# A change to a kernel

A Trainium2 kernel in Tile. Each change is traced through the code before it is run; then its result is given, and at the end why.

## The inputs

From the reference program:

~~~python
D_MODEL = 1024
BATCH = 1
SEQ = 256
DEPTH = 2
GRID_W = 64
CTX_LEN = 256
ATT_HEADS = 8
ATT_KV_HEADS = 2
ATT_HEAD_DIM = 64
ATT_GROUP = ATT_HEADS // ATT_KV_HEADS
WINDOW = 128
ATT_BLOCK = 128
ATT_SPAN = ATT_BLOCK + 2 * WINDOW
ROPE_THETA = 10000.0
ML_HEADS = 4
ML_QK_DIM = 64
ML_V_DIM = 128
ML_CHUNK = 64
ML_CONV = 5
GATE_CAP = 15.0
ATT_WIDTH = ATT_HEADS * ATT_HEAD_DIM
ATT_KV_WIDTH = ATT_KV_HEADS * ATT_HEAD_DIM
ML_QK_WIDTH = ML_HEADS * ML_QK_DIM
ML_WIDTH = ML_HEADS * ML_V_DIM
ML_GATES = 4 * ML_HEADS
MIX_WIDTH = ATT_WIDTH + ML_WIDTH
SPLIT_SIZES = (ATT_WIDTH, ATT_KV_WIDTH, ATT_KV_WIDTH, ML_QK_WIDTH, ML_QK_WIDTH, ML_WIDTH, ML_WIDTH, ML_GATES)
IN_WIDTH = ATT_WIDTH + 2 * ATT_KV_WIDTH + 2 * ML_QK_WIDTH + 2 * ML_WIDTH + ML_GATES
FFN_DIM = 2816
N_EXPERTS = 8
TOP_K = 2
EPS = 1e-6
HEAD_DIM = 64
N_MIX_HEADS = D_MODEL // HEAD_DIM
CONV_WIDTH = D_MODEL // 4
CONV_GROUPS = CONV_WIDTH // HEAD_DIM
RET_HEADS = (N_MIX_HEADS - CONV_GROUPS) // 2
def setup_inputs(seed=0):
    out = dict(first_inputs(seed))
    for name, value in second_inputs(seed + 1).items():
        if name != "x":
            out[name + "_2"] = value
    return out
def setup_inputs(seed=0):
    import zlib
    import numpy as np
    out = dict(_drawn_inputs(seed))
    spreads = {}
    factors = {'norm1_g': 3.488,
     'norm2_g': 3.143,
     'conv_b': 7.092,
     'attn_sink': 8.0,
     'g_att': 5.706,
     'g_ml': 7.583,
     'b_router': 8.0,
     'rel_bias_2': 5.198}
    for name, (base, spread) in spreads.items():
        noise = np.random.default_rng([zlib.crc32(name.encode()), seed]).standard_normal(out[name].shape)
        drawn = base * np.exp(spread * noise) if base else spread * noise
        out[name] = jnp.asarray(drawn.astype(out[name].dtype))
    for name, factor in factors.items():
        out[name] = (out[name] * factor).astype(out[name].dtype)
    return out
~~~

## The kernel

This version passes the check below. Parts that the changes do not touch are left out, as marked.

~~~python
from contextlib import ExitStack, contextmanager
import numpy as np
import concourse.bass as bass
import concourse.tile as tile
from concourse import mybir
from concourse.bass import ds
from concourse._compat import with_exitstack
F32 = mybir.dt.float32
F32R = mybir.dt.float32r
BF = mybir.dt.bfloat16
I32 = mybir.dt.int32
U32 = mybir.dt.uint32
AF = mybir.ActivationFunctionType
ALU = mybir.AluOpType
AX = mybir.AxisListType.X
PSUM = bass.MemoryType.PSUM
D = 1024
KC = 8
S = 256
T = 512
FF = 2816
NFC = FF // 128
# ... lines 23 to 32 stand in the diff
            ("ln1_g_2", 16), ("ln1_b_2", 16), ("ln2_g_2", 16), ("ln2_b_2", 16),
            ("conv_w_2", 12), ("ffn_conv_w_2", 132)]
VEC = {}
_o = 0
for _n, _r in VEC_ROWS:
    VEC[_n] = _o
    _o += _r
NV = _o
CBLOB = {}
_o = 0
for _n, _w in [("ident", 128), ("UO", 256), ("OL", 256), ("MF", 256), ("MB", 256), ("rope_p", 128),
               ("rope_c", 256), ("rope_s", 256), ("iota", 128)]:
    CBLOB[_n] = (_o, _w)
    _o += _w
# ... lines 47 to 55 left out
def constants():
# ... lines 57 to 71 left out
    P = np.zeros((128, 128), f)
    for m in range(128):
        b, d = divmod(m, 32)
        if d < 16:
            P[b * 32 + d + 16, m] = -1
        else:
            P[b * 32 + d - 16, m] = 1
    put("rope_p", P)
# ... lines 80 to 93 left out
    P = np.zeros((128, 128), f)
    for m in range(128):
        b, d = divmod(m, 64)
        if d < 32:
            P[b * 64 + d + 32, m] = -1
        else:
            P[b * 64 + d - 32, m] = 1
    put2("rot_p", P)
# ... lines 102 to 128 left out
def piece_list(name):
    if name == "w_mod":
        return [(0, 8, [(c * 256, 256)]) for c in range(24)]
    if name == "w_in":
# ... lines 133 to 136 left out
    if name in ("w_out", "w_out_2"):
# ... lines 138 to 140 left out
    if name == "ffn_w2":
        return [(k0, n, [(c * 256, 256)]) for k0, n in ((0, 8), (8, 8), (16, 6)) for c in range(4)]
    if name == "exp_w13":
        return [(k0, 4, [(c * 256, 256), (FF + c * 256, 256)]) for c in range(11) for k0 in (0, 4)]
# ... lines 145 to 158 left out
    if name == "w_down_2":
        return [(k0, n, [(c * 256, 256)]) for c in range(4) for k0, n in ((0, 8), (8, 8), (16, 6))]
    raise KeyError(name)
def piece_offsets(name):
    out, o = [], 0
    for k0, n, cols in piece_list(name):
        w = n * sum(c[1] for c in cols)
        out.append((o, n, w // n))
        o += 128 * w
    return out, o
def lay(name, w):
    parts = []
    for k0, n, cols in piece_list(name):
        rows = w[k0 * 128:(k0 + n) * 128].reshape(n, 128, -1)
        p = np.concatenate([rows[:, :, c:c + m] for c, m in cols], 2) if len(cols) > 1 else \
            rows[:, :, cols[0][0]:cols[0][0] + cols[0][1]]
# ... lines 175 to 187 stand in the diff
    dram = ctx.enter_context(tc.tile_pool(name="dr", bufs=1, space=bass.MemoryType.DRAM))
    NB = {"A": 2, "S": 3, "T": 2, "P": 1}
    turn = [0]
    def bank(tag="A"):
        return ps.tile([128, 512], F32, name="bk" + tag, tag=tag, bufs=NB[tag])
    def bank2():
        turn[0] += 1
        return bank("ASS"[turn[0] % 3])
    xT = cst.tile([128, KC, T], F32, name="xT")
    vec = cst.tile([128, NV], F32, name="vec")
    cb = cst.tile([128, NCB], F32, name="cb")
    nc.scalar.dma_start(vec, A["vecs"])
    nc.scalar.dma_start(cb[:, :NC1], A["consts"][:, :NC1])
    def C(n, lo=0, hi=None):
        o, w = CBLOB[n]
        return cb[:, o + lo:o + (w if hi is None else hi)]
    def vcol(n, j, k=1):
        return vec[:, VEC[n] + j:VEC[n] + j + k]
    ident = C("ident")
    ones = C("UO", 128)
# ... lines 208 to 215 stand in the diff
        which = 1 if kind == "raw" else 2
        turn = seq[kind] % sum(r[which] for r in rings)
        seq[kind] += 1
        for r in rings:
            if turn < r[which]:
                return r[0].tile([128, 2048 if kind == "raw" else 1024], dt, name=kind, tag=kind, bufs=r[which])
            turn -= r[which]
    def load(name, i, layer=None):
        offs, tot = piece_offsets(name)
        o, n, w = offs[i]
        src = A[name]
        raw = slot("raw", F32)
        base = o + (layer or 0) * tot
        nc.sync.dma_start(raw[:, :n * w], bass.AP(tensor=src.tensor, offset=src.offset + base,
# ... lines 230 to 253 left out
    def mm3(o, wh, wl, xh, xl, start, stop):
        PE.matmul(o, wh, xh, start=start, stop=False)
        PE.matmul(o, wh, xl, start=False, stop=False)
        PE.matmul(o, wl, xh, start=False, stop=stop)
    def mm3t(o, th, tl, wh, wl, start, stop):
        PE.matmul(o, th, wh, start=start, stop=False)
        PE.matmul(o, th, wl, start=False, stop=False)
        PE.matmul(o, tl, wh, start=False, stop=stop)
    def hilo(hi, lo, src, scale=None):
# ... lines 263 to 292 left out
    def mod_piece(l, i, whole=False, prompt=True):
        got = []
        def products():
            p = bank()
            if whole:
                raw, n, w = got
                for kc in range(KC):
                    PE.matmul(p[0:2, :256], condT[:, :, kc], raw[:, kc * w:(kc + 1) * w], start=kc == 0, stop=kc == KC - 1)
                m, sm = 2, ident[0:2, 0:2]
            else:
                wh, wl = got
                for kc in range(KC):
                    PE.matmul(p[0:4, :256], cond4[:, kc, :], wh[kc], start=kc == 0, stop=False)
                    PE.matmul(p[0:4, :256], cond4[:, kc, :], wl[kc], start=False, stop=kc == KC - 1)
# ... lines 307 to 322 left out
    def fill(n, whole=False, prompt=True):
        for j in range(min(n, len(todo))):
            for f in mod_piece(*todo.pop(0), whole, prompt)[1:]:
                f()
    def mod_scale(l, which, g):
        turn_mods()
        a = cst.tile([128, KC, 2], F32, name=f"A{l}{which}")
# ... lines 330 to 333 left out
    def rstd_of(o, p, eps):
        t = rows("sq", o.shape[-1])
        a = SC.activation(o, p, AF.Abs_reciprocal_sqrt, bias=small[:, eps:eps + 1])
        V.scalar_tensor_tensor(t, p, EPS[eps], o, op0=ALU.add, op1=ALU.mult)
        V.scalar_tensor_tensor(t, t, -0.5, o, op0=ALU.mult, op1=ALU.mult)
        return a, V.scalar_tensor_tensor(o, t, 1.5, o, op0=ALU.add, op1=ALU.mult)
    def early_table(src):
        SC.activation(small[:, 4:5], src[:, 0:1], AF.Abs_reciprocal_sqrt, bias=small[:, 0:1])
# ... lines 342 to 354 left out
    def adaln(N, a=None, b=None, full=None, idle=False):
        xa, seen, P, acc = [], [], [], []
        def chunk(c):
# ... lines 358 to 360 left out
            SC.activation(sq, xT[:, c, :N], AF.Square, scale=1.0 / 32.0)
            if idle:
                if not seen:
                    P.append(bank("T")[:, :N])
                PE.matmul(P[0], ones, sq, start=not seen, stop=len(seen) == KC - 1)
# ... lines 366 to 373 left out
            if len(seen) == KC - 1:
                P.append(bank("T")[:, :N])
                PE.matmul(P[0], ones, acc[0], start=True, stop=False)
            elif len(seen) == KC:
                PE.matmul(P[0], ones, sq, start=False, stop=True)
            for s, h in halves(N) if a is not None else []:
                SC.activation(xa[c][:, h], xT[:, c, h], AF.Copy, scale=a[:, c, s:s + 1])
        def factor():
            r = rows("rstd", N)
            rstd_of(r, P[0], 0)
# ... lines 384 to 400 left out
    def residual(l, c, p, N, j):
        for s in range(N // S):
            V.scalar_tensor_tensor(xT[:, c, s * S:(s + 1) * S], p[:, s * S:(s + 1) * S], mod[l][:, j + c, s:s + 1],
                                   xT[:, c, s * S:(s + 1) * S], op0=ALU.mult, op1=ALU.add)
    def gemm_fm(wh, wl, j, hi, lo, t0, N, p=None, start=True, stop=True, k0=0):
        if p is None:
            p = bank()[:, :N]
        n = len(wh)
        for kc in range(n):
            mm3(p, wh[kc][:, j * 128:(j + 1) * 128], wl[kc][:, j * 128:(j + 1) * 128],
                hi[k0 + kc][:, t0:t0 + N], lo[k0 + kc][:, t0:t0 + N], start and kc == 0, stop and kc == n - 1)
        return p
# ... lines 413 to 435 left out
    def token_mixing(l, last, hi, lo, after):
        NX = S if last else T
        mx = cur["b"]
        if True:
# ... lines 440 to 442 left out
            GP.dma_start(bg, bass.AP(tensor=A["b_gates"].tensor, offset=A["b_gates"].offset + 16 * l, ap=[[0, 128], [1, 16]]))
            snk = mx.tile([128, 8], F32, name="snk")
            GP.dma_start(snk, bass.AP(tensor=A["attn_sink"].tensor, offset=A["attn_sink"].offset + 8 * l, ap=[[0, 128], [1, 8]]))
            vm = mx.tile([128, 4, 4, 129], F32, name="vm")
            V.memset(vm[:, :, :, 128:129], 1.0)
            cin = [mx.tile([128, 2, 260], F32, name=f"cin{i}") for i in range(2)]
            for t in cin:
                V.memset(t[:, :, 0:2], 0.0)
                V.memset(t[:, :, 258:260], 0.0)
            qk = big("qk", (4, 2, S), F32)
            att = big("att", (4, 512), F32)
            hml = big("hml", (4, 512), F32)
            Kt = big("Kt")
            K1 = [Kt[:, g, :] for g in range(2)]
# ... lines 457 to 463 stand in the diff
            w = pieces(0, 1)
            pv = [bank(t)[:, :328] for t in "SSSP"]
            for kc in range(KC):
                for t in range(4):
                    mm3t(pv[t], hi[kc][:, t * 128:(t + 1) * 128], lo[kc][:, t * 128:(t + 1) * 128],
                         w[0][kc], w[1][kc], kc == 0, kc == KC - 1)
            for t in range(4):
                SC.copy(vtok[:, t, :], pv[t][:, :128])
                V.tensor_add(gsm[:, t, :], pv[t][:, 128:144], bg)
                SC.copy(vm[:, t, 0, 0:128], pv[t][:, 144:272])
                SC.copy(vm[:, t, 1, 0:56], pv[t][:, 272:328])
            IG = mx.tile([128, 4, 2, 4], F32, name="IG")
            LF = mx.tile([128, 4, 2, 4], F32, name="LF")
            AC = mx.tile([128, 4, 2, 4], F32, name="AC")
# ... lines 478 to 530 left out
            def mlstm_head(st, h):
# ... lines 532 to 567 left out
                def sums():
                    for t in range(2):
# ... lines 570 to 588 left out
                        hh = hml[:, 2 * st + t, h * 128:(h + 1) * 128]
# ... lines 590 to 598 left out
            def attend(g, qt, st):
                NK = 512 if st == 0 else 256
                k0 = 0 if st == 0 else 256
# ... lines 602 to 606 left out
                def unit(t, i):
                    hold = {}
                    u = 4 * t + i
                    def scores():
                        sp = bank("S")
                        q = qt[:, i, st * 256 + t * 128:st * 256 + t * 128 + 128]
                        PE.matmul(sp[:, :NK], q, K1[g][:, k0:k0 + NK], start=True, stop=False)
                        PE.matmul(sp[:, :NK], q, K2[g][:, k0:k0 + NK], start=False, stop=st == 1)
# ... lines 615 to 620 left out
                        P = hold["P"] = t2k("P")
                        SC.activation(P[:, :NK], sp[:, :NK], AF.Exp, bias=nm[:, u:u + 1], accum_out=den[:, u:u + 1])
                    def turned():
                        pt = bank("T")
                        for k in range(nk):
                            PE.transpose(pt[:, k * 128:(k + 1) * 128], hold["P"][:, k * 128:(k + 1) * 128], ident)
                        PT = hold["PT"] = t2k("PT")
                        (SC.copy if g or i % 2 else V.tensor_copy)(PT[:, :NK], pt[:, :NK])
                    def sums():
                        if not po:
                            po.append(bank("P"))
                        for k in range(nk):
                            PE.matmul(po[0][:, u * 64:(u + 1) * 64], hold["PT"][:, k * 128:(k + 1) * 128],
                                      vtok[:, (k0 // 128) + k, g * 64:(g + 1) * 64], start=k == 0, stop=k == nk - 1)
# ... lines 635 to 642 left out
                        for t in range(2):
                            V.tensor_mul(att[:, 2 * st + t, g * 256:(g + 1) * 256].rearrange("p (i e) -> p i e", e=64),
# ... lines 645 to 648 left out
            def values(t, w):
                p = bank()[:, :328]
                for kc in range(KC):
                    mm3t(p, hi[kc][:, t * 128:(t + 1) * 128], lo[kc][:, t * 128:(t + 1) * 128],
                         w[0][kc], w[1][kc], kc == 0, kc == KC - 1)
                SC.copy(vm[:, t, 1, 56:128], p[:, :72])
                SC.copy(vm[:, t, 2:4, 0:128], p[:, 72:].rearrange("p (h d) -> p h d", d=128))
            def queries(qt, j, w):
                p = gemm_fm(*w, j, hi, lo, 0, NX)
# ... lines 658 to 666 left out
            def out_gates(i, j, w):
                p = gemm_fm(*w, j, hi, lo, 0, NX)
# ... lines 669 to 678 left out
            def state():
                ktk = bank()
                for c in range(2):
                    for t in range(2):
                        PE.transpose(ktk[:, t * 256 + c * 128:t * 256 + c * 128 + 128], qk[:, 2 + c, 1, t * 128:(t + 1) * 128], ident)
                kw = [t2k("kw").rearrange("p (t e) -> p t e", t=2) for _ in range(2)]
                for d in range(2):
                    for t in range(2):
                        V.tensor_mul(kw[d][:, t, :].rearrange("p (h e) -> p h e", h=4),
                                     ktk[:, t * 256:(t + 1) * 256].rearrange("p (h e) -> p h e", h=4),
                                     WK[:, t, 4 * d:4 * d + 4][:, :, None].to_broadcast([128, 4, 64]))
                for c in range(2):
                    p = bank("T")
                    for s in range(2):
                        h = 2 * c + s
                        for d in range(2):
                            for t in range(2):
# ... lines 696 to 702 stand in the diff
            wh, wl = piece("w_in", 5, l)
            p = gemm_fm(wh, wl, 0, hi, lo, 0, T)
            kf = t2k("kf")
            SC.copy(kf, p)
            rope(kf[:, :S], kf[:, :S])
            for g in range(2):
                b = slice(64 * g, 64 * g + 64)
                o = slice(64 - 64 * g, 128 - 64 * g)
                SC.copy(K1[g][b, :], kf[b, :])
                V.tensor_sub(K2[g][b, :], kf[b, :], K1[g][b, :].bitcast(F32))
                SC.copy(K1[g][o, :], kf[b, :])
                V.tensor_sub(K2[g][o, :], kf[b, :], K1[g][b, :].bitcast(F32))
            def job(ids, fs, cost):
# ... lines 716 to 722 stand in the diff
                f()
            w = pieces(7)
            for j in range(2):
                conv_chunk(j, gemm_fm(*w, j, hi, lo, 0, NX), (0,) if last else (0, 1))
            gates()
            units = [u for st in sts for u in attend(0, Q[0], st)]
            jv = job((2, 3), [lambda w, t=t: values(t, w) for t in range(4)], 1.4)
            Q[1] = big("qst")
            jq = job((8,), [lambda w, j=j: queries(Q[1], j, w) for j in range(2)], NX // 256)
            mods = [mod_piece(*todo.pop(0)) for _ in range(FE[l])]
            run(units, [jv] + mods[0:3] + [jq] + mods[3:6])
            mods = mods[6:]
            mh, ml = act_pair()
            def finish(st, ml_part):
                tt = slice(2 * st, 2 * st + 2)
                cols = slice(st * S, st * S + S)
                def norms():
                    if not ml_part:
                        for t in range(2 * st, 2 * st + 2):
                            jk = t2k("jka")
                            SC.activation(jk, att[:, t, :], AF.Square, scale=float(512 ** -0.5), accum_out=ssa[:, t:t + 1])
                    x = ssm if ml_part else ssa
                    SC.activation(x[:, tt], x[:, tt], AF.Sqrt, bias=eps6)
                    V.reciprocal(x[:, tt], x[:, tt])
                    for t in range(2 * st, 2 * st + 2):
                        if not ml_part:
                            V.tensor_scalar(att[:, t, :], att[:, t, :], ssa[:, t:t + 1], None, op0=ALU.mult)
                        else:
                            V.tensor_mul(hml[:, t, :].rearrange("p (h d) -> p h d", h=4),
                                         hml[:, t, :].rearrange("p (h d) -> p h d", h=4),
                                         ssm[:, t, :][:, :, None].to_broadcast([128, 4, 128]))
                def turn(c):
                    p = bank("T")
                    for t in range(2):
                        src = att if c < 4 else hml
                        PE.transpose(p[:, t * 128:(t + 1) * 128], src[:, 2 * st + t, (c % 4) * 128:(c % 4 + 1) * 128], ident)
                    if c < 4:
                        z, g = p[:, :S], vcol("g_att", 4 * l + c)
                    else:
                        z, g = t1k("zz"), gh[:, 4 * l + c - 4:4 * l + c - 3]
                        V.scalar_tensor_tensor(z, om[:, c - 4, cols], 1.0, p[:, :S], op0=ALU.add, op1=ALU.mult)
                    SC.activation(mh[c][:, cols], z, AF.Copy, scale=g)
# ... lines 765 to 771 stand in the diff
            units, early, late = [], [], []
            for i, st in enumerate(sts):
                for k in range(8):
                    units += uh[4 * i + k:4 * i + k + 1] if k < 4 else []
                    units += ua[8 * i + k:8 * i + k + 1]
                    if k == 1:
                        units += early
                    if k == 3:
                        units += late
                    if k == 5 and st == 0:
                        units += finish(0, True)
                early, late = finish(st, True), finish(st, False)
# ... lines 784 to 797 stand in the diff
            P = [bank2()[:, :NX] for _ in range(2 * n)]
            for k in (4, 0):
                for c in range(2 * n):
                    wh, wl = w[c // 2]
                    gemm_fm(wh[k:k + 4], wl[k:k + 4], c % 2, mh, ml, 0, NX, P[c], k == 4, k == 0, k)
                    if k == 0:
                        residual(l, 2 * i + c, P[c], NX, 16)
                        after(2 * i + c)
# ... lines 806 to 812 stand in the diff
        for i in (0, 4):
            prefetch("w_mod", i, 0)
        prefetch("w_in", 0, 0)
        chunk, factor, _ = adaln(T)
        for c in range(KC):
            chunk(c)
        r = factor()
        xn = big8("xn")
        hi, lo = act_pair()
# ... lines 822 to 829 stand in the diff
                    split["w_in", i, 0] = piece("w_in", i, 0, room)
            for c in (2 * q, 2 * q + 1):
                V.tensor_mul(xn[c], xT[:, c, :], r)
            cc = slice(2 * q, 2 * q + 2)
            gv = vcol("norm1_g", 2 * q, 2)[:, :, None].to_broadcast([128, 2, 2])
            V.scalar_tensor_tensor(a[:, cc, :], mod[0][:, 8 + 2 * q:10 + 2 * q, :], 1.0, gv, op0=ALU.add, op1=ALU.mult)
            for c in (2 * q, 2 * q + 1):
                h = t2k("h")
                for s, k in halves(T):
                    if c < HA:
                        SC.activation(hi[c][:, k], xn[c][:, k], AF.Identity, scale=a[:, c, s:s + 1], bias=b[:, c, s:s + 1])
                    V.tensor_scalar(h[:, k], xn[c][:, k], a[:, c, s:s + 1], b[:, c, s:s + 1], op0=ALU.mult, op1=ALU.add)
                if c >= HA:
                    SC.copy(hi[c], h)
                V.tensor_sub(lo[c], h, hi[c].bitcast(F32))
        nc.sync.dma_start(cb[:, NC1:], A["consts"][:, NC1:])
        nxt = []
        def after(c):
            if not nxt:
# ... lines 849 to 858 stand in the diff
            G = []
            for i in range(k0 // 2, (k0 + n) // 2):
                w = [piece("ffn_w1", i), piece("ffn_w3", i)]
                if i == 0:
                    P4 = [bank2() for _ in range(4)]
                    for kc in range(KC):
                        for m in range(4):
                            wh, wl = w[m // 2]
                            gemm_fm(wh[kc:kc + 1], wl[kc:kc + 1], m % 2, hi, lo, 0, T, P4[m], kc == 0, kc == KC - 1, kc)
                sl = []
                for j in range(2):
                    p = P4[j] if i == 0 else gemm_fm(*w[0], j, hi, lo, 0, T, bank2())
                    s = t2k("sil")
                    SC.activation(s, p, AF.Silu)
                    sl.append(s)
                g = big("G")
                for j in range(2):
                    p = P4[2 + j] if i == 0 else gemm_fm(*w[1], j, hi, lo, 0, T, bank2())
                    V.tensor_mul(sl[j], sl[j], p)
                    hilo(g[:, 2 * j, :], g[:, 2 * j + 1, :], sl[j])
                    G.append((g[:, 2 * j, :], g[:, 2 * j + 1, :]))
                fill(FD[i], False, False)
            if k0 == 16:
                nxt = adaln(T, *mod_scale(1, 1, "norm1_g"))
            for c in range(4):
                wh, wl = piece("ffn_w2", (0 if k0 == 0 else 4 if k0 == 8 else 8) + c)
                for j in range(2):
                    p = bank2()
                    for kc in range(n):
                        mm3(p, wh[kc][:, j * 128:(j + 1) * 128], wl[kc][:, j * 128:(j + 1) * 128],
                            G[kc][0], G[kc][1], kc == 0, kc == n - 1)
# ... lines 890 to 899 stand in the diff
        def after(c):
            if not nxt:
# ... lines 902 to 911 stand in the diff
        cmb = mp.tile([128, 2, 8], F32, name="cmb")
        sel8 = mp.tile([128, 2, 8], F32, name="sel8")
        rank = mp.tile([128, 2, 8], F32, name="rank")
        cmax = mp.tile([1, 1], I32, name="cmax")
        ring2 = mpx.enter_context(tc.tile_pool(name="ring2", bufs=1))
        rings.append((ring2,) + R2)
        rp = mp
        h32 = accY = xT[:, :, S:]
        wr = rp.tile([128, KC, 8], F32, name="wr")
        br = rp.tile([8, 1], F32, name="br")
        GP.dma_start(wr, A["w_router"].rearrange("(k p) e -> p k e", p=128))
        GP.dma_start(br, bass.AP(tensor=A["b_router"].tensor, offset=A["b_router"].offset, ap=[[1, 8], [1, 1]]))
        for i in range(NPRE):
            prefetch("exp_w13", i, 0)
# ... lines 926 to 929 left out
        for i in range(NS):
# ... lines 931 to 953 left out
        V.tensor_sub(rank, p[:, :16].rearrange("p (t e) -> p t e", t=2), sel8)
# ... lines 955 to 963 left out
        def choice():
# ... lines 965 to 971 left out
            for t in range(2):
                V.tensor_scalar(o1[:, t, :], o1[:, t, :], w2[:, t, 0:1], None, op0=ALU.mult)
                V.scalar_tensor_tensor(cmb[:, t, :], o2[:, t, :], w2[:, t, 1:2], o1[:, t, :], op0=ALU.mult, op1=ALU.add)
# ... lines 975 to 981 left out
        def gather(e):
            O = mp.tile([128, 2, 2, 128], F32R, name="O", bufs=1)
            for j in range(2):
                for t in range(2):
                    made[0] = V.tensor_scalar(O[:, t, j, :], C("iota"), rank[:, t, e + j:e + j + 1], sel8[:, t, e + j:e + j + 1],
# ... lines 987 to 997 left out
        def scatter(e, yh, yl, OT):
            for q in range(4):
# ... lines 1000 to 1005 left out
                ay = accY[:, 2 * q:2 * q + 2, :]
                pa = p.rearrange("p (a b) -> p a b", a=2)
                if e == 0:
                    SC.copy(ay, pa)
                elif e < 7:
                    V.tensor_add(ay, ay, pa)
                for d in range(2 if e == 7 else 0):
                    given(2 * q + d, pa[:, d, :])
                    nxt[0](2 * q + d)
        def given(c, y):
            V.scalar_tensor_tensor(xT[:, c, :S], y, mod[1][:, 40 + c, 0:1], xT[:, c, :S], op0=ALU.mult, op1=ALU.add)
        last, made = [None], [None]
        nx, back = gather(0), None
        with tc.issue_after(last[0].ins):
            choice()
# ... lines 1021 to 1030 stand in the diff
            for t in range(2):
                PE.matmul(p[:, 0:1], O[:, t, j, :].bitcast(F32), cmb[:, t, e:e + 1], start=t == 0, stop=t == 1)
            ws = mp.tile([128, 1], F32, name="ws", bufs=2)
            V.tensor_copy(ws, p[:, 0:1])
            p = bank("T")
            for t in range(2):
                PE.transpose(p[:, t * 128:(t + 1) * 128], O[:, t, j, :].bitcast(F32), ident)
            OT = mp.tile([128, S], F32R, name="OT", bufs=2)
            SC.copy(OT, p[:, :S])
            GT = []
            for i in range(11):
                p = bank()
                for k in range(2):
                    wh, wl = piece("exp_w13", 2 * i + k, e)
                    for kc in range(4):
                        mm3t(p, hg[0][:, 4 * k + kc, j, :], hg[1][:, 4 * k + kc, j, :], wh[kc], wl[kc],
                             k == 0 and kc == 0, k == 1 and kc == 3)
# ... lines 1048 to 1058 left out
                if i == ISC and back:
# ... lines 1060 to 1063 left out
            for i in range(11):
                if i == IGA and e == 1:
                    for k in range(i, i + NPRE):
                        prefetch("exp_w2", k, e)
                    nmax = nc.values_load(cmax[0:1, 0:1], min_val=0, max_val=256)
                    with tc.If(nmax > 128):
                        with tc.For_i(0, 8, 1) as ev:
                            overflow(tc, mp, bank, A, ev, rank, sel8, cmb, htk, accY, C, ident)
                if i == IGA and j == 1 and e < 7:
                    nx = gather(e + 1)
                if i == IGA and e == 7:
                    for c in range(KC):
                        given(c, accY[:, c, :])
                wh, wl = piece("exp_w2", i, e)
                for c in range(2):
                    gh_, gl_ = GT[i][0][:, c * 128:(c + 1) * 128], GT[i][1][:, c * 128:(c + 1) * 128]
                    for q in range(2):
                        mm3t(yb[q], gh_, gl_, wh[c][:, q * 512:(q + 1) * 512], wl[c][:, q * 512:(q + 1) * 512],
                             i == 0 and c == 0, i == 10 and c == 1)
            yh = mp.tile([128, D], F32R, name="yh")
            yl = mp.tile([128, D], F32R, name="yl")
            w = 512 if e < 7 else 256
            for q in range(0, D, w):
                sl, y = slice(q, q + w), yb[q // 512][:, q % 512:q % 512 + w]
                SC.activation(yh[:, sl], y, AF.Copy, scale=ws)
# ... lines 1089 to 1102 stand in the diff
    bias = b2.tile([128, 6, 384], F32, name="bias")
    cur.update(b=b2, w=b2, nb=4, n2=6, n1=NT1)
    def C2(n):
        o, w = CBLOB2[n]
        return cb2[:, o:o + w]
    def pair8():
        hi = b2.tile([128, KC, S], F32R, name="ph", tag="ph", bufs=2)
        lo = b2.tile([128, KC, S], F32R, name="pl", tag="pl", bufs=2)
        return [hi[:, c, :] for c in range(KC)], [lo[:, c, :] for c in range(KC)]
    X = [xT[:, c, :S] for c in range(KC)]
    hi, lo = pair8()
    r = nxt[1]()
# ... lines 1115 to 1121 stand in the diff
        GP.dma_start(rbt[0:32, :], A["rel_bias_2"])
        hk = b2.tile([128, 6, 256], F32, name="hk")
        def rows_of():
            p = bank("T")
            PE.matmul(p[0:6, :384], rbt, C2("buck")[0:33, :], start=True, stop=True)
            u = b2.tile([6, 384], F32, name="u")
            V.tensor_copy(u, p[0:6, :384])
            ud = dram.tile([6, 384], F32, name="ud")
            nc.sync.dma_start(ud, u)
            nc.sync.dma_start(hk, bass.AP(tensor=ud.tensor, offset=ud.offset, ap=[[1, 128], [384, 6], [1, 256]]))
        def spread(h):
            p = bank("T")
            PE.matmul(p[:, :256], C2("anti"), hk[:, h, :], start=True, stop=True)
            V.tensor_copy(bias[:, h, 128:384], p[:, :256])
            SC.copy(bias[:, h, 0:128], p[:, 128:256])
        return rows_of, spread
    def layernorm(l, which, final=False):
        g, b = f"ln{which}_g_2", f"ln{which}_b_2"
        sh = b2.tile([128, S], F32, name="lnsh")
        s12 = b2.tile([128, 2 * S], F32, name="lns")
        pp = []
        def squares(c):
            SC.activation(xT[:, c, S:], X[c], AF.Square, scale=1.0 / 32.0)
        def chunk(c, p):
# ... lines 1146 to 1150 left out
            if c == 2:
# ... lines 1152 to 1162 left out
                V.tensor_add(s12, xT[:, 0, :], xT[:, 1, :])
# ... lines 1164 to 1166 left out
            if c < KC - 2:
                V.tensor_add(s12, s12, xT[:, c, :])
# ... lines 1169 to 1175 left out
            PE.matmul(pp[0][:, S:2 * S], ones, xT[:, c, S:], start=False, stop=c == KC - 1)
        def rest():
# ... lines 1178 to 1183 left out
            for c in range(NZ):
                V.tensor_sub(X[c], X[c], mu)
            anchor[:] = rstd_of(r, v, 1)
            with tc.issue_after(anchor[1].ins):
                for c in range(KC):
                    if c >= NZ:
                        V.tensor_sub(X[c], X[c], mu)
                    z = xT[:, c, S:]
# ... lines 1192 to 1201 left out
                    elif c % 2:
                        nc.sync.dma_start(out[:, c - 1:c + 1, :], xT[:, c - 1:c + 1, :S])
            return hi, lo
        return chunk, rest
    def mixer(l, hi, lo, after):
        with tc.tile_pool(name=f"hm{l}", bufs=1, reuse_waits="tile") as mx:
# ... lines 1208 to 1210 left out
            def tok(P2, t3, w, k, t):
                for kc in k:
                    mm3t(P2[t], hi[kc][:, t * 128:(t + 1) * 128], lo[kc][:, t * 128:(t + 1) * 128],
                         w[0][kc], w[1][kc], kc == 0, kc == KC - 1)
                if kc == KC - 1:
# ... lines 1216 to 1228 left out
            def gemm(f):
                P = []
                def step(w, j):
                    if j == 0:
                        P.append(bank())
                    p = gemm_fm(*w, j, hi, lo, 0, S, P[0][:, j * S:(j + 1) * S])
# ... lines 1235 to 1260 left out
            def silu2(k0):
                def f(j, p):
                    SC.activation(rg[:, k0 + j, :], p, AF.Tanh, scale=0.5)
                    V.scalar_tensor_tensor(rg[:, k0 + j, :], rg[:, k0 + j, :], 1.0, p, op0=ALU.add, op1=ALU.mult)
# ... lines 1265 to 1278 left out
            def pair_bank(h):
                if h % 2 == 0:
                    po[0] = bank("P")
# ... lines 1282 to 1287 left out
            def retention(h):
# ... lines 1289 to 1297 left out
                def sums():
# ... lines 1299 to 1311 left out
                    SC.activation(st[:, 1, :], st[:, 1, :], AF.Sqrt, bias=small[:, 3:4], scale=4.0)
# ... lines 1313 to 1317 left out
            def moba(h):
                c, b = h // 2, slice(64 * (h % 2), 64 * (h % 2) + 64)
                hold = {}
                def scores():
# ... lines 1322 to 1330 left out
                    P = hold["P"] = t2k("P")
# ... lines 1332 to 1334 left out
                    for t, (c0, c1) in enumerate(((0, 128), (128, 384))):
                        SC.activation(P[:, c0:c1], z[:, c0:c1], AF.Exp, bias=m[:, t:t + 1],
                                      accum_out=den[0][:, t, h % 2:h % 2 + 1])
                def turned():
                    pt = bank("T")
                    for k in range(3):
                        PE.transpose(pt[:, k * 128:(k + 1) * 128], hold["P"][:, k * 128:(k + 1) * 128], ident)
# ... lines 1342 to 1366 left out
            P2 = [bank2()[:, :384] for _ in range(2)]
            for kc in range(KC):
                for t in range(2):
                    tok(P2, rv, w, (kc,), t)
            qk = [rotated(((qr, 0), (qr, 1))), rotated(((qr, 2), (kr, 0))), rotated(((kr, 1), (kr, 2)))]
            for i in range(2):
                for f in job(4 + i, qk[i])[1:]:
                    f()
            w2 = []
            PV = []
            def tok_step(k, t):
                if not PV:
                    PV.extend(bank()[:, :384] for _ in range(2))
                tok(PV, mv, w2, k, t)
# ... lines 1381 to 1398 stand in the diff
                for k0, k1 in ((0, 4), (6, 8), (4, 6)) if i == 0 else ((0, 4), (4, 8)):
                    for c in range(2 * n):
                        wh, wl = w[c // 2]
                        last = k0 == 4
                        gemm_fm(wh[k0:k1], wl[k0:k1], c % 2, mh, ml, 0, S, P[c], k0 == 0, last, k0)
                        if last:
                            after(2 * i + c, P[c])
                    if i == 0 and k0 == 0:
                        turn(ym, 2)
    def conv_ffn(l, hi, lo, after):
        with tc.tile_pool(name=f"cf{l}", bufs=1, reuse_waits="tile") as fp:
            ca = [fp.tile([128, 2, S + 2], F32, name=f"ca{i}") for i in range(2)]
            for t in ca:
                V.memset(t[:, :, 0:2], 0.0)
            F = []
            fh8, fl8 = pair8()
            for i in range(11):
                w = [piece("w_up_2", 2 * i, l)]
                if i == 0:
# ... lines 1418 to 1428 stand in the diff
                    for j in range(2):
                        gemm_fm(*w[0], j, hi, lo, 0, S, P[j])
                a = ca[i % 2]
                if i:
                    SC.copy(a[:, :, 2:], p.rearrange("p (j t) -> p j t", j=2))
                for j in range(0 if i else 2):
                    SC.copy(a[:, j, 2:], P[j])
                y = t2k("fy")
                for j in range(2):
                    w_ = lambda k: vcol("ffn_conv_w_2", 66 * l + 22 * k + 2 * i + j)
                    yj = y[:, j * S:(j + 1) * S]
                    V.tensor_scalar(yj, a[:, j, 0:S], w_(0), None, op0=ALU.mult)
                    for k in (1, 2):
                        V.scalar_tensor_tensor(yj, a[:, j, k:k + S], w_(k), yj, op0=ALU.mult, op1=ALU.add)
                SC.activation(y, y, AF.Gelu)
                if i:
                    w.append(piece("w_up_2", 2 * i + 1, l))
                    p = bank()
                    for j in range(2):
                        gemm_fm(*w[1], j, hi, lo, 0, S, p[:, j * S:(j + 1) * S])
                    V.tensor_mul(y, y, p)
                for j in range(0 if i else 2):
                    V.tensor_mul(y[:, j * S:(j + 1) * S], y[:, j * S:(j + 1) * S], P[2 + j])
# ... lines 1452 to 1458 left out
                    fh, fl = [[t[:, j, :] for j in range(2)] for t in (fh, fl)]
                F.append((fh, fl))
            for c in range(4):
                P2 = [bank2()[:, :S] for _ in range(2)]
                for q in range(3):
                    wh, wl = piece("w_down_2", 3 * c + q, l)
                    n = len(wh)
                    for j in range(2):
                        for kc in range(n):
                            k = 8 * q + kc
                            mm3(P2[j], wh[kc][:, j * 128:(j + 1) * 128], wl[kc][:, j * 128:(j + 1) * 128],
                                F[k // 2][0][k % 2], F[k // 2][1][k % 2], k == 0, k == NFC - 1)
                        if q == 2:
                            after(2 * c + j, P2[j])
# ... lines 1473 to 1490 stand in the diff
    e1 = ds(ev, 1)
    def tile_of(tag, shape, bufs=1):
        return mp.tile([128] + list(shape), F32, name="o" + tag, tag=tag, bufs=bufs)
    col = tile_of("ocol", (2, 3))
    for t in range(2):
        V.tensor_copy(col[:, t, 0:1], rank[:, t, e1])
        V.tensor_copy(col[:, t, 1:2], sel8[:, t, e1])
        V.tensor_copy(col[:, t, 2:3], cmb[:, t, e1])
        V.tensor_scalar(col[:, t, 0:1], col[:, t, 0:1], -128.0, None, op0=ALU.add)
    O4 = tile_of("O", (4, 128))
    O = O4[:, 0:2, :]
    for t in range(2):
        V.tensor_scalar(O[:, t, :], C("iota"), col[:, t, 0:1], col[:, t, 1:2], op0=ALU.is_equal, op1=ALU.mult)
# ... lines 1504 to 1523 left out
    def load(name, i):
# ... lines 1525 to 1527 left out
        src = A[name].rearrange("(e r) -> e r", r=tot)
# ... lines 1529 to 1533 left out
    for i in range(11):
        pp = bank()
        for k in range(2):
            w = load("exp_w13", 2 * i + k)
            for kc in range(4):
                PE.matmul(pp, hg[:, 4 * k + kc, :], w[:, kc, :], start=k == 0 and kc == 0, stop=k == 1 and kc == 3)
# ... lines 1540 to 1556 left out
    for d in range(KC):
        p = bank("T")
        PE.matmul(p[:, :S], y[:, d * 128:(d + 1) * 128], OT, start=True, stop=True)
        V.tensor_add(accY[:, d, :], accY[:, d, :], p[:, :S])
_IN = ["vecs", "consts", "consts2", "xT", "b_gates", "attn_sink", "b_router", "w_router", "rel_bias_2",
       "w_mod", "w_in", "w_out", "ffn_w1", "ffn_w3", "ffn_w2", "exp_w13", "exp_w2",
       "w_in_2", "w_out_2", "w_up_2", "w_down_2"]
def arrays_of(inputs):
# ... lines 1565 to 1568 left out
    xc = np.concatenate([f["x"][0], f["ctx"][0]], 0)
    a["xT"] = np.ascontiguousarray(xc.reshape(T, KC, 128).transpose(2, 1, 0))
# ... lines 1571 to 1573 left out
    for n in ("w_mod", "w_in", "w_out", "w_in_2", "w_out_2", "w_up_2", "w_down_2"):
# ... lines 1575 to 1580 left out
def kernel(**inputs):
# ... lines 1582 to 1590 left out
    with tile.TileContext(nc) as tc:
        tile_kernel(tc, aps, o)
# ... lines 1593 to 1595 left out
~~~

## The check

Each version is built for the chip and then run in the instruction-level simulator with its race detector on. The run must end, and the outputs must be finite and agree with the reference within bounds. A version can fail by a data race, a semaphore race, a deadlock, NaN or inf, wrong values, a read of memory that it has not written, or a refusal by the build. The simulator fills memory that was never written with NaN and refuses most reads of bytes that still belong to an earlier tile. Tile gives a tile its slot at its first write; tiles of one tag take their slots in the order in which the code first writes them, while other ready work may be reordered; a deadlock over slots is found when the kernel is built. The race detector takes semaphore waits and drains, with what follows from them, as order. Queue order serves between TensorE's matmuls and transposes, except in the row-tile case below; on another engine it does not order a compute instruction's write after an earlier compute instruction's read, whatever the distance. It also counts as data races, when nothing orders them, two engines on one PSUM bank and 32-partition quadrant, reads included; two matmuls from different row tiles of one tiling mode into one bank and quadrant; and two Pool instructions in which different Q7 cores both read or both write the same 16 partitions, the cores being counted from each operand's start partition. A wait on an engine's compute instruction covers its earlier compute instructions. Most reads of SBUF or PSUM bytes last written under another tensor's name are refused, padding included.

## Change 1, to the kernel above

~~~diff
--- before.py
+++ after.py
@@ -23,10 +23,9 @@
 NEG = -1.0e30
 ALPHA = (2.0 * 2) ** 0.25
 EPS = (1e-6, 1e-5)
-NPRE, R2, ISC, IGA = 3+int('42'[0]), (4, 2), 2, 3
+NPRE, R2, ISC, IGA = 7, (4, 2), 2, 3
 HA = 2
-FA = ((0, 0), (0, 0), (0, 0), (0, 0))
-NT1, KG, NZ, NS = 8, 1, 2, 1
+NT1, NZ, NS = 8, 2, 1
 FB, FC, FD, FE = 2, 2, (0, 1, 1, 1, 1, 1, 1, 1, 1, 1, 1), (12, 10)
 VEC_ROWS = [("c", 8), ("c_ctx", 8), ("norm1_g", 16), ("norm2_g", 16), ("final_g", 8), ("b_mod", 96),
             ("conv_w", 40), ("conv_b", 8), ("g_att", 8), ("g_ml", 8),
@@ -175,13 +174,9 @@
         parts.append(p.transpose(1, 0, 2).reshape(-1))
     return np.concatenate(parts)
 @with_exitstack
-def tile_kernel(ctx, tc, A, out, dbg=None, stop=None, mark=lambda s: None):
+def tile_kernel(ctx, tc, A, out):
     nc = tc.nc
     V, SC, PE, GP = nc.vector, nc.scalar, nc.tensor, nc.gpsimd
-    dbg = dbg or {}
-    def dump(name, ap):
-        if name in dbg:
-            nc.sync.dma_start(dbg[name], ap)
     cst = ctx.enter_context(tc.tile_pool(name="cst", bufs=1))
     ring = ctx.enter_context(tc.tile_pool(name="ring", bufs=1))
     ps = ctx.enter_context(tc.tile_pool(name="ps", bufs=1, space=PSUM))
@@ -208,8 +203,7 @@
     small = cst.tile([128, 8], F32, name="small")
     for i, e in enumerate(EPS + (4 * EPS[1],)):
         V.memset(small[:, (0, 1, 3)[i]:(0, 1, 3)[i] + 1], e)
-    V.memset(small[:, 2:3], 1.0)
-    eps6, eps5, one1 = small[:, 0:1], small[:, 1:2], small[:, 2:3]
+    eps6 = small[:, 0:1]
     rings = [(ring, 3, 8)]
     seq = {"raw": 0, "hl": 0}
     def slot(kind, dt):
@@ -457,7 +451,6 @@
             K2 = [Kt[:, 2 + g, :] for g in range(2)]
             def tmpm(tag, w=512, bufs=2, dt=F32):
                 return mx.tile([128, w], dt, name=tag, tag=tag, bufs=bufs)
-            mark(f"mix{l}.w_in")
             def pieces(*ids):
                 ws = [piece("w_in", i, l) for i in ids]
                 return sum((w[0] for w in ws), []), sum((w[1] for w in ws), [])
@@ -696,7 +689,6 @@
                                 PE.matmul(p[64 * s:64 * s + 64, d * 129:(d + 1) * 129], kw[d][:, t, 64 * h:64 * h + 64],
                                           vm[:, 2 + t, h, :], start=t == 0, stop=t == 1)
                     SC.copy(CA[:, c], p[:, :258].rearrange("p (d e) -> p d e", d=2))
-            mark(f"mix{l}.conv")
             w = pieces(4)
             for j in range(2):
                 conv_chunk(2 + j, gemm_fm(*w, j, hi, lo, 0, T), (0, 1))
@@ -716,7 +708,6 @@
                 w = []
                 return [cost, lambda: w.extend(pieces(*ids))] + [lambda f=f: f(w) for f in fs]
             run = runner()
-            mark(f"mix{l}.att0")
             sts = (0,) if last else (1, 0)
             Q = [big("qst"), None]
             for f in job((6,), [lambda w, j=j: queries(Q[0], j, w) for j in range(2)], 2)[1:]:
@@ -765,7 +756,6 @@
                     V.scalar_tensor_tensor(ml[c][:, cols], z, g, mh[c][:, cols].bitcast(F32), op0=ALU.mult, op1=ALU.subtract)
                 c0 = 4 if ml_part else 0
                 return [(norms, None, None)] + [(None, None, lambda c=c: (turn(c), turn(c + 1))) for c in (c0, c0 + 2)]
-            mark(f"mix{l}.att1")
             om = big("om", (4, 512), F32)
             ua = [u for st in sts for u in attend(1, Q[1], st)]
             uh = [mlstm_head(st, h) for st in sts for h in range(4)]
@@ -784,14 +774,10 @@
             jg = [job((9 + i,), [lambda w, j=j, i=i: out_gates(i, j, w) for j in range(2)], NX // 256) for i in range(2)]
             run([(None, None, state)] + units + [(None,) * 3] * 2, jg[:1] + mods[:1] + jg[1:] + mods[1:] +
                 [(2,) + mod_piece(*todo.pop(0), True)[1:] for _ in range(len(todo) if last else 0)])
-            mark(f"mix{l}.fin")
-            dump(f"att{l}", att)
-            dump(f"hml{l}", hml)
             for fs in late:
                 for f in fs:
                     if f:
                         f()
-        mark(f"mix{l}.w_out")
         turn_mods()
         for i, n in ((0, 2), (2, 1), (3, 1)):
             w = [piece("w_out", i + j, l) for j in range(n)]
@@ -806,7 +792,6 @@
     gh = cst.tile([128, 8], F32, name="gh")
     V.tensor_scalar(gh, vcol("g_ml", 0, 8), 0.5, None, op0=ALU.mult)
     todo += [(l, i) for l in range(2) for i in (0, 4, 1, 5, 2, 6, 3, 7) + tuple(range(8, 24))]
-    mark("mix0.ada")
     with phase("main", 10, 5, 3):
         for i in range(4):
             nc.sync.dma_start(xT[:, 2 * i:2 * i + 2, :], A["xT"][:, 2 * i:2 * i + 2, :])
@@ -822,8 +807,6 @@
         a = cst.tile([128, KC, 2], F32, name="A01")
         b = mod[0][:, 0:8, :]
         for q in range(4):
-            for f in FA[q]:
-                fill(1, f)
             if q == 0:
                 for i in range(2):
                     room = [big(n).rearrange("p a b -> p (a b)") for n in ("wh", "wl")]
@@ -849,10 +832,6 @@
                 nxt.extend(adaln(T, *mod_scale(0, 2, "norm2_g")))
             nxt[0](c)
         token_mixing(0, False, hi, lo, after)
-        dump("x1", xT)
-        if stop == "mix0":
-            return
-        mark("ffn0")
         fill(FB, True)
         hi, lo = nxt[2]()
         for k0, n in ((0, 8), (8, 8), (16, 6)):
@@ -890,10 +869,6 @@
                     residual(0, 2 * c + j, p, T, 40)
                     if k0 == 16:
                         nxt[0](2 * c + j)
-        dump("x2", xT)
-        if stop == "ffn0":
-            return
-        mark("mix1.ada")
         fill(FC, True)
         hi, lo = nxt[2]()
         nxt = []
@@ -902,10 +877,6 @@
                 nxt.extend(adaln(S, *mod_scale(1, 2, "norm2_g"), xT[:, :, S:]))
             nxt[0](c)
         token_mixing(1, True, hi, lo, after)
-    dump("x3", xT)
-    if stop == "mix1":
-        return
-    mark("moe.route")
     mpx = ExitStack()
     with phase("moe", 0, 3, 0) as mp:
         htk = mp.tile([128, 2, 2, D], F32R, name="htk")
@@ -1021,10 +992,7 @@
         with tc.issue_after(made[0].ins):
             for i in range(NS, NS + 2):
                 split["exp_w13", i, 0] = piece("exp_w13", i, 0)
-        dump("rank", rank)
-        dump("cmb", cmb)
         for e in range(8):
-            mark(f"moe.{e}")
             j = e % 2
             O, hg = nx
             p = bank("T")
@@ -1089,14 +1057,8 @@
                 V.scalar_tensor_tensor(yl[:, sl], y, ws, yh[:, sl].bitcast(F32), op0=ALU.mult, op1=ALU.subtract)
             back = (e, yh, yl, OT)
         scatter(*back)
-        mark("moe.end")
         rings.pop()
         mpx.close()
-        dump("accY", accY)
-    dump("x4", xT)
-    if stop == "moe":
-        return
-    mark("b2.pre")
     b2 = ctx.enter_context(tc.tile_pool(name="b2", bufs=1))
     cb2 = b2.tile([128, NCB2], F32, name="cb2")
     GP.dma_start(cb2, A["consts2"])
@@ -1115,7 +1077,6 @@
     for c in range(KC):
         V.scalar_tensor_tensor(X[c], X[c], vcol("final_g", c), r, op0=ALU.mult, op1=ALU.mult)
         hilo(hi[c], lo[c], X[c])
-    dump("xsb", xT)
     def position_bias():
         rbt = b2.tile([33, 6], F32, name="rbt")
         V.memset(rbt, NEG)
@@ -1381,18 +1342,15 @@
                 flush()
             jt = [1.5, lambda: w2.extend(pieces(2, 3))] + [lambda t=t: tok_step(range(KC), t) for t in range(2)]
             jm = [job(7 + i, plain((((qm, 0), (qm, 1)), ((qm, 2), (km, 0)), ((km, 1), (km, 2)))[i])) for i in range(3)]
-            mark(f"b2.{l}.ret")
             none = (None,) * 3
             units = [(None, None, pb[0]) if l == 0 else none] + [retention(h) for h in range(6)]
             if l == 0:
                 units += [(None, None, lambda h=h: (pb[1](h), pb[1](h + 1))) for h in (0, 2, 4)]
             run(units, [job(6, qk[2]), jt] + jm)
-            mark(f"b2.{l}.moba")
             T = lambda y, c: (None, None, lambda: turn(y, c))
             M = [moba(h) for h in range(6)]
             units = M[:3] + [T(yt, 0)] + M[3:4] + [T(yt, 1)] + M[4:5] + [T(ym, 0), T(yt, 2), T(ym, 1)] + M[5:] + [none] * 2
             run(units, [job(10, silu2(0)), job(11, silu2(2), 1), job(12, conv_c), job(13, conv_h), job(14, conv_b)])
-            mark(f"b2.{l}.w_out")
             for i, n in ((0, 2), (2, 1), (3, 1)):
                 w = [piece("w_out_2", i + j, l) for j in range(n)]
                 P = [bank2()[:, :S] for _ in range(2 * n)]
@@ -1418,11 +1376,10 @@
                     with tc.issue_after(anchor[0].ins), tc.issue_after(anchor[1].ins):
                         w.append(piece("w_up_2", 1, l))
                     P = [bank2()[:, :S] for _ in range(4)]
-                    for k0 in range(0, KC, KG):
+                    for kc in range(KC):
                         for m in (0, 1, 2, 3):
                             wh, wl = w[m // 2]
-                            for kc in range(k0, k0 + KG):
-                                gemm_fm(wh[kc:kc + 1], wl[kc:kc + 1], m % 2, hi, lo, 0, S, P[m], kc == 0, kc == KC - 1, kc)
+                            gemm_fm(wh[kc:kc + 1], wl[kc:kc + 1], m % 2, hi, lo, 0, S, P[m], kc == 0, kc == KC - 1, kc)
                 else:
                     p = bank()
                     P = [p[:, :S], p[:, S:]]
@@ -1473,18 +1430,12 @@
     anchor = []
     pb = position_bias()
     for l in range(2):
-        mark(f"b2.{l}.w_in")
         n1 = layernorm(l, 1)
         mixer(l, hi, lo, n1[0])
-        mark(f"b2.{l}.ln1")
         hi, lo = n1[1]()
-        dump(f"ln1{l}", xT)
-        mark(f"b2.{l}.ffn")
         n2 = layernorm(l, 2, l == 1)
         conv_ffn(l, hi, lo, n2[0])
-        mark(f"b2.{l}.ln2")
         hi, lo = n2[1]()
-        dump(f"ln2{l}", xT)
 def overflow(tc, mp, bank, A, ev, rank, sel8, cmb, htk, accY, C, ident):
     nc = tc.nc
     V, SC, PE = nc.vector, nc.scalar, nc.tensor
~~~

### Trace

1. The hunks, in the diff's order.
- Constants: `NPRE` goes from `3+int('42'[0])` to `7`; `FA` and `KG` are deleted; `NT1, NZ, NS` keep 8, 2, 1.
- Signature of `tile_kernel`: `dbg`, `stop`, `mark` and the inner `dump` are removed.
- `small`: the memset of column 2 to 1.0 and the names `eps5`, `one1` are removed; `eps6` stays.
- `token_mixing`: `mark` calls and `dump("att..")`, `dump("hml..")` are removed.
- Main phase: `mark`, the loop `for f in FA[q]: fill(1, f)`, the dumps and three `stop` returns are removed.
- MoE: `mark`, dumps and the `stop == "moe"` return are removed.
- Second block: `mark` and dumps are removed.
- `conv_ffn`, i == 0: the double loop over `k0` and `kc` with `KG` becomes one loop over `kc`.
- Layer loop at the end: marks and dumps are removed.
No tile shape, pool tag or semaphore is named in an added line.

2. `NPRE`. `'42'[0]` is `'4'`, `int('4')` is 4, and 3+4 = 7. The new literal is 7. `for i in range(NPRE): prefetch("exp_w13", i, 0)` runs i = 0..6 both ways, and `for k in range(i, i + NPRE)` at `i == IGA` = 3 runs k = 3..9 both ways, below the 11 of `exp_w2`. `R2`, `ISC` and `IGA` read (4, 2), 2, 3 on both sides. Identical.

3. `NT1, KG, NZ, NS = 8, 1, 2, 1` unpacks to NT1 = 8, KG = 1, NZ = 2, NS = 1. The new `NT1, NZ, NS = 8, 2, 1` gives the same three, with the order of names matched to the order of values. Uses: `n1=NT1`, `range(NZ)`, `c >= NZ`, `range(NS)`, `range(NS, NS + 2)`. All keep their values.

4. `FA`. The old loop in `for q in range(4)` is `for f in FA[q]: fill(1, f)`, with `FA[q]` = (0, 0). Each trip calls `fill(1, 0)`. Is that a no-op because of the zeros? The signature is `def fill(n, whole=False, prompt=True)`, so n = 1 and whole = 0. The zero is the `whole` flag, not the count.
`min(1, len(todo))` is 1 while `todo` is not empty, and each call pops one entry and runs `mod_piece(l, i, 0, True)[1:]`. So the old code made two modulation pieces per q, eight over the four trips. The removal is a real change of work and needs following.

5. What do the eight pieces hold? `todo += [(l, i) for l in range(2) for i in (0, 4, 1, 5, 2, 6, 3, 7) + tuple(range(8, 24))]`, so the first eight popped are (0,0), (0,4), (0,1), (0,5), (0,2), (0,6), (0,3), (0,7). `piece_list("w_mod")` makes piece i cover columns i*256 to i*256+255, i.e. two chunks of 128. Pieces 0..3 are chunks 0..7 and pieces 4..7 are chunks 8..15 of layer 0.
In trip q = 0 the old pops are (0,0) and (0,4): chunks 0, 1 and 8, 9. In trip q = 3 they are (0,3) and (0,7): chunks 6, 7 and 14, 15.

6. Who reads these? In the same trip, `V.scalar_tensor_tensor(a[:, cc, :], mod[0][:, 8 + 2 * q:10 + 2 * q, :], 1.0, gv, ...)` reads chunks 8+2q and 9+2q, the second piece of that trip. `b = mod[0][:, 0:8, :]` is read as `b[:, c, s:s + 1]` for c = 2q, 2q+1, the first piece of that trip. The match with the removed fills is exact: q = 0 needs (0,0) and (0,4), q = 1 needs (0,1) and (0,5), q = 2 needs (0,2) and (0,6), q = 3 needs (0,3) and (0,7).

7. Is there another writer before q = 0 reads? Printed lines of the main phase before the loop: the `xT` loads; `prefetch("w_mod", i, 0)` for i in (0, 4); `prefetch("w_in", 0, 0)`; `adaln(T)`, `chunk(c)`, `factor()`; `xn`, `hi, lo`; `a` and `b`. Prefetch fetches weights (its body is left out), and only pieces 0 and 4 are named, so pieces 1, 2, 3, 5, 6, 7 are not even fetched.
`adaln(T)` takes `a=None`, so its `halves(N) if a is not None` branch is empty. Inside the q loop, the `if q == 0:` body prints `big("wh")`/`big("wl")` rooms and `piece("w_in", i, 0, room)`, which concern `w_in`. `turn_mods()` has an omitted body; its printed calls are in `mod_scale` and after the mixing runs, both later than this loop.

8. Can a later fill supply them? The next consumers of `todo` are in `token_mixing`: `mods = [mod_piece(*todo.pop(0)) for _ in range(FE[l])]`, FE[0] = 12, and `fill(FB, True)` after it. These now pop (0,0), (0,4) and so on, but they are written in the program after the q loop. Tile tracks dependencies by the order in which the code writes instructions, so a read traced before any write has no producer; a later write is only ordered after it. The later fill cannot feed the earlier read.

9. What do the bytes hold? `mod[0]` is a tile in layer-indexed `mod`; its allocation and any initial write lie in left-out lines. Biases from `b_mod` are expected where the products are turned, in `mod_piece`'s remaining lines. On the printed lines nothing fills `mod[0]` chunks 0..15 before the first `scalar_tensor_tensor` on it. So the first use, chunks 8, 9 at q = 0, reads memory that was never written. The count also corroborates: old pops in layer 0 are 8 + 12 + FB 2 = 22 before the ffn, where `FD` adds 10 across i = 1..10 in the k0 loop, then `FC` 2 and FE[1] = 10, with the rest popped by `range(len(todo) if last else 0)`: 8+12+2+10+2+10 = 44 of 48, and 4 remain. With the removal 12 remain, still fully consumed. So no index error comes first, only lateness.

10. A further lateness: `adaln(T, *mod_scale(0, 2, "norm2_g"))` in `after` needs chunks of the third scale and shift, and `residual(l, 2 * i + c, ..., 16)` reads `mod[0]` chunks 16..23, pieces 8..11. Old pops by then: 8 + 12 = 20 pieces, pieces 0..19. New: 12 pops, pieces 0..11. Chunks 16..23 are covered, but chunks 32..39 (pieces 16..19) for norm2's scale would not be. This is a second unwritten read, later than the first.

11. `small[:, 2:3]`. Writes remain for columns 0, 1, 3. Printed readers: `small[:, eps:eps + 1]` with eps 0 or 1, `small[:, 0:1]`, `small[:, 3:4]`, and the write of column 4 by `early_table`. No printed line uses `one1` or `eps5`; left-out lines could, but an unused name is what the printed code shows. Nothing to fail here.

12. `dump` with empty `dbg` emits nothing, and `mark` defaults to a lambda that returns None; `stop` is None so no return fires. How `kernel` calls is printed: `tile_kernel(tc, aps, o)`, three arguments, which fits the new signature. These removals emit no instruction and drop no wait.

13. `KG` = 1: old `for k0 in range(0, 8, 1)`, inner `range(k0, k0 + 1)`, so kc = k0, and m runs 0..3 inside. New: kc outer, m inner. First trip kc = 0, m = 0..3 with `start` True; kc = 7 with `stop` True. The same matmul order into `P[0..3]`. Does the name `k0` survive elsewhere in `conv_ffn`? The printed uses there take `k` and `kc` only. Closed.

14. Weighing. Marks, dumps, `NPRE`, `KG` and `small` are neutral on the printed lines. The deleted `FA` loop is not: its zeros are `whole`, and its eight calls produce the shift and scale that the same trips read. The first fault, met on every schedule, is the read of `mod[0][:, 8:10, :]` at q = 0 before any write. The forecast is a refused or NaN read of unwritten memory, first as an unwritten read; NaN in the results would be its other face, and wrong values would need an initial fill in an unseen line.

Verdict before the run: it reads memory that it has not written, or goes out of bounds (chance of passing: 3 in 100).

### Result

The version read memory that it had not written, or went out of bounds.

~~~text
RuntimeError: Attempt to read data for sbuf tensor mod0_82 (id: 13) accessed memory that's uninitialized
~~~

## Trying a fix

Steps 4 to 7 found it: the message's `mod0_82` is the tile of `mod[0]`, read uninitialized because `fill(1, f)` over `FA[q]` is gone. Two pieces per `q`, with `whole` false, must be made before the reads; restoring them also mends step 10's late chunks.

~~~diff
--- before.py
+++ after.py
@@ -808,4 +808,5 @@
         b = mod[0][:, 0:8, :]
         for q in range(4):
+            fill(2)
             if q == 0:
                 for i in range(2):
~~~

`fill(2)` pops the same two entries in the same order as two calls of `fill(1, 0)`, with `whole` false and `prompt` true, at the old place in the loop. Eight pieces are again made before their readers, and the later pops from `todo` regain their old positions. `FA` stays deleted. The remaining risk is a left-out line that still uses a removed name or column 2 of `small`; the printed lines show none. Chance of passing: 96 in 100.

The patched version passed the check.

The run confirms that two pops per `q` give the first norm's reads their writers, and that no left-out line needed a removed name; the patched version was not run on a chip. The patch cures the fault and adds no order that the kernel before the change lacked. It gives up one part of the change, the removal of the eight pieces' work, while `FA` stays deleted. The printed lines show no other place to mend.

## Why change 1 failed

The rule that decides is that a version can fail by a read of memory that it has not written; the check states it, and here no write of these bytes stood earlier in the program. Before the change the two calls of `fill` at the head of each trip protected these lines. That the first read at q = 0 is the instruction refused is likely, since the message gives no instruction. A chip would be harmed: by the code, the scale and bias of the first norm would be whatever the memory held (not run).

The trace in hindsight. The forecast was right. Steps 4 to 6 decided it and hold. Step 10 miscounts in calling norm2's scale and shift the third, since they are the second pair, and it names only the scale chunks as late: with 12 pops and the two of `fill(FB, True)`, pieces 14 and 15, which hold norm2's shift in chunks 28 to 31, would be missing too. The recounts hold: 48 entries in `todo`, 44 popped by the counted calls before and 36 after the change, leaving 4 and 12. The result settles step 9's doubt whether a left-out line initialises `mod[0]`: the bytes read were unwritten. Step 7 rested on left-out bodies of `turn_mods` and prefetch. That `mod0_82` is the tile of `mod[0]`, and that `mod_piece` writes it, also rests on left-out lines; the name in the message and the passing patch bear it out. Step 1 places three `stop` returns in the main phase, but the third, for `mix1`, stands after that phase; nothing turns on it. Step 10's second fault was not run; the patched version does not have it, as 8 + 12 pops cover pieces 0 to 19.

To carry over. When a clean-up deletes a loop over a table of zeros, bind each zero to its parameter in the callee's signature, and check whether the call pops or writes something that the same trip reads.
